# A change to a kernel

A Trainium2 kernel in raw Bass. Each change is traced through the code before it is run; then its result is given, and at the end why.

## The inputs

From the reference program:

~~~python
D_MODEL = 1024
BATCH = 1
SEQ = 1024
DEPTH = 1
DEC_BATCH = 8
DEC_SEQ = 8
PAST_LEN = 2048
PAGE_SIZE = 128
ATTN_HEADS = 8
HEAD_DIM = 64
ATTN_WIDTH = ATTN_HEADS * HEAD_DIM
N_KV_HEADS = 2
KV_GROUP = ATTN_HEADS // N_KV_HEADS
IDX_HEADS = 8
IDX_DIM = 64
INDEX_TOPK = 256
ROPE_THETA = 500000.0
Q_BLOCK = 128
CONV_CH = D_MODEL - ATTN_WIDTH
CONV_WIDTH = 31
D_FF = 4 * D_MODEL
RMS_EPS = 1e-6
LN_EPS = 1e-5
IN_SIZES = (ATTN_WIDTH, N_KV_HEADS * HEAD_DIM, N_KV_HEADS * HEAD_DIM,
            IDX_HEADS * IDX_DIM, IDX_DIM, IDX_HEADS, CONV_CH, CONV_CH)
D_IN = sum(IN_SIZES)
kernel_name = 'hymba_conformer_dsa_decoder_step'
_drawn_inputs = setup_inputs
def setup_inputs(seed: int = 0) -> dict:
    key = jax.random.key(seed)
    ks = jax.random.split(key, 24)
    n_pages = PAST_LEN // PAGE_SIZE
    n_used = DEC_BATCH * n_pages
    n_pool = n_used + n_used // 4
    nrm = jax.random.normal
    f32 = jnp.float32
    page_table = jax.random.permutation(ks[0], n_pool)[:n_used].reshape(DEC_BATCH, n_pages).astype(jnp.int32)
    return {
        'x_prompt': nrm(ks[1], (BATCH, SEQ, D_MODEL), f32),
        'x_sample': nrm(ks[2], (DEC_BATCH, DEC_SEQ, D_MODEL), f32),
        'cache_k': nrm(ks[3], (DEPTH, n_pool, PAGE_SIZE, N_KV_HEADS, HEAD_DIM), f32),
        'cache_v': nrm(ks[4], (DEPTH, n_pool, PAGE_SIZE, N_KV_HEADS, HEAD_DIM), f32),
        'cache_idx_k': nrm(ks[5], (DEPTH, n_pool, PAGE_SIZE, IDX_DIM), f32),
        'state_conv': 0.5 * nrm(ks[6], (DEPTH, DEC_BATCH, CONV_WIDTH - 1, CONV_CH), f32),
        'page_table': page_table,
        'norm_mix_pre': 1.0 + 0.05 * nrm(ks[7], (DEPTH, D_MODEL), f32),
        'w_in': nrm(ks[8], (DEPTH, D_MODEL, D_IN), f32) * D_MODEL ** -0.5,
        'conv_dw_w': nrm(ks[9], (DEPTH, CONV_WIDTH, CONV_CH), f32) * CONV_WIDTH ** -0.5,
        'conv_dw_b': 0.02 * nrm(ks[10], (DEPTH, CONV_CH), f32),
        'conv_ln_g': 1.0 + 0.05 * nrm(ks[11], (DEPTH, CONV_CH), f32),
        'conv_ln_b': 0.02 * nrm(ks[12], (DEPTH, CONV_CH), f32),
        'w_out': nrm(ks[13], (DEPTH, ATTN_WIDTH + CONV_CH, D_MODEL), f32) * (ATTN_WIDTH + CONV_CH) ** -0.5,
        'norm_mix_post': 1.0 + 0.05 * nrm(ks[14], (DEPTH, D_MODEL), f32),
        'norm_mlp_pre': 1.0 + 0.05 * nrm(ks[15], (DEPTH, D_MODEL), f32),
        'w_up': nrm(ks[16], (DEPTH, D_MODEL, D_FF), f32) * D_MODEL ** -0.5,
        'w_down': nrm(ks[17], (DEPTH, D_FF, D_MODEL), f32) * D_FF ** -0.5,
        'norm_mlp_post': 1.0 + 0.05 * nrm(ks[18], (DEPTH, D_MODEL), f32),
    }
def setup_inputs(seed=0):
    import zlib
    import numpy as np
    out = dict(_drawn_inputs(seed))
    spreads = {}
    factors = {'conv_ln_b': 3.777}
    for name, (base, spread) in spreads.items():
        noise = np.random.default_rng([zlib.crc32(name.encode()), seed]).standard_normal(out[name].shape)
        drawn = base * np.exp(spread * noise) if base else spread * noise
        out[name] = __import__('jax').numpy.asarray(drawn.astype(out[name].dtype))
    for name, factor in factors.items():
        out[name] = (out[name] * factor).astype(out[name].dtype)
    return out
~~~

## The kernel

This version passes the check below. Parts that the changes do not touch are left out, as marked.

~~~python
from contextlib import ExitStack
import numpy as np
import concourse.bass as bass
from concourse import mybir
F32 = mybir.dt.float32
BF16 = mybir.dt.bfloat16
U32 = mybir.dt.uint32
I32 = mybir.dt.int32
ALU = mybir.AluOpType
ACT = mybir.ActivationFunctionType
AX_X = mybir.AxisListType.X
P = 128
D = 1024
KC = D // P
SEQ = 1024
NB = 8
NT = 8
T = SEQ + NB * NT
RT = SEQ // P + 1
PAST = 2048
PAGE = 128
NPG = PAST // PAGE
RUN = PAST // P
# ... lines 24 to 26 left out
NKV = 2
# ... lines 28 to 30 left out
CC = CCH // P
# ... lines 32 to 46 left out
TCH = ((0, 384), (384, 384), (768, T - 768))
# ... lines 48 to 62 left out
PH = 8
# ... lines 64 to 66 left out
XP = (HIST + 2 + SEQ) // PH
XS = (HIST + 2 + NT) // PH
XT = XP + NB * XS
XRUN = XT - XS + 1
XO = T // PH
STEPS = 5
# ... lines 73 to 78 stand in the diff
        bank = [ps[:, i, :] for i in range(8)]
        def sb_in(stack, name, shape, dt=F32):
            return stack.enter_context(nc.sbuf_tensor(name, shape, dt))
        def sem(name):
            return whole.enter_context(nc.semaphore(name))
        m = {}
        m["by_channel"] = nc.dram_tensor("by_channel", (P, CC, PH, XT), F32).ap()
        m["by_time"] = nc.dram_tensor("by_time", (P, CC, PH, XO), F32).ap()
        m["identf"] = sb_in(whole, "identf", [P, P])
        with ExitStack() as normed:
            m["xhiA"] = sb_in(normed, "xhiA", [P, CC, T], mybir.dt.float32r)
        m["moT"] = sb_in(whole, "moT", [P, KC, T])
        m["gvec"] = sb_in(whole, "gvec", [P, 2 * KC + CC * 3])
# ... lines 92 to 99 stand in the diff
                m["kiH"] = sb_in(indexer, "kiH", [P, T], F32R)
                m["kiL"] = sb_in(indexer, "kiL", [P, T], F32R)
            m["qT"] = sb_in(qkv, "qT", [P, GRP, T])
            m["mask"] = sb_in(qkv, "mask", [P, MK_COLS], BF16)
            m["up"] = sb_in(qkv, "up", [P, NCG, XT])
            m["kT"] = sb_in(qkv, "kT", [P, T])
# ... lines 106 to 109 left out
            with ExitStack() as weights:
                w0 = sb_in(weights, "w0", [P, KC, 512])
# ... lines 112 to 130 left out
def phase_project(nc, st, sem, sb_in, ps, bank, m, a, out):
    identf, hT, wslot, gvec, neghalf = m["identf"], m["hT"], m["w"], m["gvec"], m["neghalf"]
    NPAIR = NB // 2
# ... lines 134 to 174 left out
    s_z = sem("p_z")
# ... lines 176 to 187 left out
    s_kt = sem("p_kt")
    s_ke = sem("p_ke")
    s_s = sem("p_s")
# ... lines 191 to 221 left out
    with nc.Block() as block:
# ... lines 223 to 250 left out
        def _(pool):
# ... lines 252 to 266 left out
            def braid_pages(pr):
                pool.wait_ge(s_pg, 32 * (pr + 1))
                if pr >= 1:
                    pool.wait_ge(s_kt, NPG // 4 * pr)
# ... lines 271 to 285 left out
            def rotate(u):
# ... lines 287 to 299 left out
                nc.gpsimd.tensor_tensor(x1, t[0], t[1], ALU.subtract).then_inc(s_ro, 1)
# ... lines 301 to 315 left out
        def _(act):
# ... lines 317 to 328 left out
            def take_z(u):
                g, i = units[u]
                n = rows_of(i)
                act.wait_ge(s_z, u + 1)
# ... lines 333 to 340 left out
                nc.scalar.copy(z[0:n, u % 2, 0:GRP_COLS[g]], src[0:n, 0:GRP_COLS[g]]).then_inc(s_ze, 1)
            def take_pages(e):
                act.wait_ge(s_kt, e + 1)
                pr, q = e // (NPG // 4), e % (NPG // 4)
                nc.scalar.copy(kiS[pr][:, q * 512:(q + 1) * 512], bank[2 + e % 2]).then_inc(s_ke, 1)
# ... lines 346 to 353 left out
            for k, (i, h) in enumerate(steps):
# ... lines 355 to 357 left out
                act.wait_ge(s_s, k + 1)
# ... lines 359 to 361 left out
            for q, (c, s, n, pr) in enumerate(ssteps):
                k = len(steps) + q
                act.wait_ge(s_s, k + 1)
# ... lines 365 to 370 left out
        def _(pe):
# ... lines 372 to 386 left out
            def project(u):
# ... lines 388 to 396 left out
                last.then_inc(s_z, 1)
# ... lines 398 to 415 left out
            def turn_pages(e):
# ... lines 417 to 423 left out
                last.then_inc(s_kt, 1)
            pe.wait_ge(s_pad, 1)
            for k, (i, h) in enumerate(steps):
# ... lines 427 to 434 left out
                last.then_inc(s_s, 1)
            pe.wait_ge(s_ke, NPAIR * NPG // 4)
            pe.wait_ge(s_set, 2 + NPAIR)
# ... lines 438 to 447 left out
            for q, (c, s, n, pr) in enumerate(ssteps):
                k = len(steps) + q
                pe.wait_ge(s_r, k - 3 if q >= 4 else len(steps))
                keys = kiS[pr][:, s:s + n] if s < PAST else kiN[:, pr, :]
                nc.tensor.matmul(bank[4 + q % 4][:, 0:n], bqi[:, pr, :, :, :].rearrange("p a h t -> p (a h t)"),
                                 keys, start=True, stop=True).then_inc(s_s, 1)
# ... lines 454 to 457 left out
        def _(dve):
# ... lines 459 to 497 left out
                    last = nc.vector.tensor_copy(m["kT"][:, cols], src[:, 1, :])
# ... lines 499 to 511 left out
            nc.vector.tensor_tensor(wtmp[:], bank[W_EVENT % 2][:, 0:NPAIR * NH].rearrange("p (r h) -> p r h", r=NPAIR),
                                    hsel[:].unsqueeze(1).broadcast_to([P, NPAIR, NH]), ALU.mult).then_inc(s_set, 1)
# ... lines 514 to 536 left out
            for c, (s, n) in enumerate(key_chunks(KEYS)):
                dve.wait_ge(s_sw, NPAIR * (c + 1))
# ... lines 539 to 543 left out
def phase_select(nc, st, sem, sb_in, ps, bank, m, a, out):
    identf, hT, wslot, gvec = m["identf"], m["hT"], m["w"], m["gvec"]
    kT, kH, kL = m["kT"], m["kH"], m["kL"]
    moT, mask, maskS, scoresS = m["moT"], m["mask"], m["maskS"], m["scoresS"]
    up, by_channel, by_time = m["up"], m["by_channel"], m["by_time"]
# ... lines 549 to 607 left out
    s_qh = m["s_qh"] = sem("s_qh")
    s_ql = m["s_ql"] = sem("s_ql")
    s_iw = sem("s_iw")
    s_ow = m["s_ow"] = sem("s_ow")
# ... lines 612 to 625 left out
    s_z = sem("s_z")
# ... lines 627 to 661 left out
    with nc.Block() as block:
        @block.sync
        def _(sp):
# ... lines 665 to 701 left out
            for c in range(2):
                for r in range(PH):
                    sp.dma_start(by_time.rearrange("(q h) c o x -> c o h q x", q=PH)[c, PH - 1 - r],
                                 up[r * CG:(r + 1) * CG, c * PH:(c + 1) * PH, 0:XO]).then_inc(s_ow, 16)
            sp.wait_ge(s_ow, 16 * 2 * PH)
# ... lines 707 to 710 left out
        def _(pool):
# ... lines 712 to 733 left out
            def diagonal(g):
                if g == WS:
                    pool.wait_ge(s_z, RT)
# ... lines 737 to 742 left out
            def rotate(i):
# ... lines 744 to 757 left out
                nc.gpsimd.tensor_tensor(x1, t[0], t[1], ALU.subtract).then_inc(s_ro, 1)
# ... lines 759 to 775 left out
            pool.wait_ge(s_z, RT)
# ... lines 777 to 779 left out
        def _(act):
# ... lines 781 to 797 left out
            def take_q(i):
                n = rows_of(i)
                act.wait_ge(s_z, i + 1)
                if i >= 3:
                    act.wait_ge(s_tq, i - 2)
                nc.scalar.copy(z[0:n, i % 3, :], bank[2 + EVENTS.index(("q", i)) % 6][0:n, 0:QC]).then_inc(s_ze, 1)
            def take_u(q):
# ... lines 805 to 812 left out
                nc.scalar.copy(ua[:, q % 2, 0:w], bank[b0][:, 0:w]).then_inc(s_g, 1)
            def take_conv(k):
# ... lines 815 to 819 left out
                nc.scalar.copy(up[:, g0:g0 + ng, SEQ // PH:XO], late).then_inc(s_ce, 1)
# ... lines 821 to 835 left out
            nc.scalar.copy(tail[0:HIST, 0, :], bank[0][0:HIST, :]).then_inc(s_te, 1)
            act.wait_ge(s_tr, HEV + 2)
            nc.scalar.copy(tail[0:SROWS, 1, :], bank[1][0:SROWS, :]).then_inc(s_te, 1)
# ... lines 839 to 859 left out
            for kv in range(NKV):
                for half in (kv, 1 - kv):
                    nc.scalar.copy(kH[half * HD:(half + 1) * HD, kv, :], kT[kv * HD:(kv + 1) * HD, 0:SEQ]).then_inc(s_kh, 1)
            act.wait_ge(s_tqe, RT)
            for r in range(2):
                i = SEQ // P - 1 - r
                for kv in range(NKV):
                    rows = slice(kv * HD, (kv + 1) * HD)
                    nc.scalar.copy(qS[rows, r, kv, :, :], qT[rows, :, i * P:(i + 1) * P]).then_inc(s_qh, 1)
# ... lines 869 to 871 left out
        def _(pe):
# ... lines 873 to 917 left out
            def project_q(e, i):
# ... lines 919 to 923 left out
                last.then_inc(s_z, 1)
# ... lines 925 to 947 left out
        def _(dve):
# ... lines 949 to 1045 left out
            for r in range(2):
                i = SEQ // P - 1 - r
                for kv in range(NKV):
                    rows, low = slice(kv * HD, (kv + 1) * HD), slice((1 - kv) * HD, (2 - kv) * HD)
                    dve.wait_ge(s_qh, NKV * r + kv + 1)
                    nc.vector.tensor_tensor(qS[low, r, kv, :, :], qT[rows, :, i * P:(i + 1) * P],
                                            qS[rows, r, kv, :, :], ALU.subtract).then_inc(s_ql, 1)
def phase_attend(nc, st, sem, sb_in, ps, bank, m, a, out):
    gvec, neghalf = m["gvec"], m["neghalf"]
    conv = m["moT"][:, CC:KC, :]
    identf, moT, mask, maskS = m["identf"], m["moT"], m["mask"], m["maskS"]
# ... lines 1057 to 1062 stand in the diff
    mx = sb_in(st, "mx", [P, 4])
    rsum = sb_in(st, "rsum", [P, 2, NH])
    rsmall = sb_in(st, "rsmall", [P, 2, NH])
    rinv = sb_in(st, "rinv", [P, NH * HD])
    page_row = m["page_row"]
    kpage = sb_in(st, "kpage", [P, 2, RUN * P])
    vpage0 = sb_in(st, "vpage0", [P, 2, RUN * P])
    kpT = sb_in(st, "kpT", [P, 2, PAST])
    vnew = sb_in(st, "vnew", [NT, NB, P])
    bq = sb_in(st, "bq", [P, NB, NKV, GRP, NT])
    probS = sb_in(st, "probS", [P, KEYS])
    late = sb_in(st, "late", [P, 2 * NKV * SEQ])
    sm = sb_in(st, "sm", [P, 3, NPAIR])
    aoS = sb_in(st, "aoS", [P, 2, P])
    ones = sb_in(st, "ones", [P, P])
# ... lines 1078 to 1088 stand in the diff
    probST = late[:, 0:NST].rearrange("p (j t) -> p j t", t=P)
    gate = late[:, NST:NST + CC * 384].rearrange("p (c t) -> p c t", c=CC)
    ln_wide = [bank[1 + 2 * (n % 2)][:, 0:384] for n in range(len(TCH))]
    ln_var = [bank[1 + 2 * (n % 2)][:, 384:384 + RT] for n in range(len(TCH))]
    s_c = sem("a_c")
    s_vn = sem("a_vn")
    s_z = sem("a_z")
    s_bq = sem("a_bq")
    s_kp = [sem(f"a_kp{i}") for i in range(2)]
    s_vp = [sem(f"a_vp{i}") for i in range(2)]
    s_s = sem("a_s")
    s_m = sem("a_m")
# ... lines 1101 to 1103 left out
    s_o = sem("a_o")
    s_ri = sem("a_ri")
    s_am = sem("a_am")
    s_kt = sem("a_kt")
    s_ke = sem("a_ke")
    s_ss = sem("a_ss")
# ... lines 1110 to 1113 left out
    s_so = sem("a_so")
# ... lines 1115 to 1122 left out
    s_var = sem("a_var")
    s_ve = sem("a_ve")
    s_rs = sem("a_rs")
    s_dg = sem("a_dg")
    s_bc = sem("a_bc")
# ... lines 1128 to 1133 stand in the diff
    WIDE = NH + LAG
    LOOPS = NHD + LAG + 2
    VAL = LAG + 2
    turns, wide_turn = [], []
    for j in range(LOOPS):
        if LAG <= j < NHD + LAG:
# ... lines 1140 to 1154 left out
    ln_step = lambda j, after: (j - LNJ - after) // 7 if (j - LNJ - after) % 7 == 0 and 0 <= (j - LNJ - after) // 7 < len(TCH) else None
    with nc.Block() as block:
        @block.sync
        def _(sp):
            for c in range(2, 4):
                for r in range(PH):
                    sp.dma_start(by_time.rearrange("(q h) c o x -> c o h q x", q=PH)[c, PH - 1 - r],
                                 up[r * CG:(r + 1) * CG, c * PH:(c + 1) * PH, 0:XO]).then_inc(s_ow, 16)
            sp.dma_start(ones[:], a["ones"]).then_inc(s_c, 16)
            sp.wait_ge(s_ow, 16 * 4 * PH)
            sp.dma_start(conv[:, 2:4, :].rearrange("p c (o x) -> p c o x", o=PH), m["by_time"][:, 2:4, :, :]
# ... lines 1166 to 1171 stand in the diff
                pool.indirect_dma_start(out=dst, out_offset=None,
                                        in_=cache.rearrange("a (q r) c -> (a q) (r c)", r=RUN),
                                        in_offset=bass.IndirectOffsetOnAxis(ap=page_row[:, b:b + 1], axis=0)
                                        ).then_inc(s, 16)
            def split_query(r):
                i = heads[r * NH][0]
                if r >= 2:
                    pool.wait_ge(s_s, NH * (r - 1))
                for kv in range(NKV):
                    rows = slice(kv * HD, (kv + 1) * HD)
                    nc.gpsimd.tensor_copy(qS[rows, r % 2, kv, :, :], qT[rows, :, i * P:(i + 1) * P]).then_inc(s_qh, 1)
                for kv in range(NKV):
                    rows, low = slice(kv * HD, (kv + 1) * HD), slice((1 - kv) * HD, (2 - kv) * HD)
# ... lines 1185 to 1201 stand in the diff
                r = rows_of(tiles[-1])
                if r < P:
# ... lines 1204 to 1208 left out
                                        ALU.pow).then_inc(s_rs, 1)
            for r in range(2, NBLK):
# ... lines 1211 to 1216 stand in the diff
            def load_keys(pr):
# ... lines 1218 to 1231 stand in the diff
                j, b0, nb = turns[e]
                act.wait_ge(s_t, e + 1)
                if j >= 4:
                    act.wait_ge(s_o, j // 2 - 1)
                nc.scalar.copy(probT[:, j // 2 % 2, j % 2, b0:b0 + nb, :],
                               bank[4 + e % 2].rearrange("p (b t) -> p b t", t=P)[:, 0:nb, :]).then_inc(s_e, 1)
            def take_wide(r):
                act.wait_ge(s_t, wide_turn[r] + 1)
                if r >= 1:
                    act.wait_ge(s_am, r)
                nc.scalar.copy(rwide[:], bank[4 + wide_turn[r] % 2]).then_inc(s_e, 1)
            def squares(n):
                t0, w = TCH[n]
                act.wait_ge(s_cen, n + 1)
                if n >= 1:
                    act.wait_ge(s_var, n)
                nc.scalar.activation(sq[:, :, 0:w], conv[:, :, t0:t0 + w], ACT.Square).then_inc(s_sq, 1)
            for j in range(LOOPS):
                if j < NHD:
                    i, g, kv = heads[j]
                    n = P * (i + 1)
                    act.wait_ge(s_m, j + 1)
# ... lines 1254 to 1256 left out
                    nc.scalar.activation(prob[:, j % 4, 0:n], prob[:, j % 4, 0:n], ACT.Exp, scale=-1.0,
                                         bias=mx[:, j % 4:j % 4 + 1],
                                         accum_out=rsum[:, r % 2, g * NKV + kv:g * NKV + kv + 1]).then_inc(s_p, 1)
# ... lines 1260 to 1266 left out
            def take_pages(e):
                act.wait_ge(s_kt, e + 1)
                b, q = e // (NPG // 4), e % (NPG // 4)
                if b >= 2 and q == 0:
                    act.wait_ge(s_ss, b // 2)
                nc.scalar.copy(kpT[:, b % 2, q * 512:(q + 1) * 512], bank[5 + e % 2]).then_inc(s_ke, 1)
# ... lines 1273 to 1292 left out
            for e in range(PT + 2):
                take_pages(e)
# ... lines 1295 to 1301 stand in the diff
                    for e in range(PT * (k + 2), PT * (k + 3)):
                        take_pages(e)
                if k < len(TCH):
                    swish(k)
        @block.tensor
        def _(pe):
            def scores(j):
                i, g, kv = heads[j]
                if j % NH == 0:
                    pe.wait_ge(s_ql, 2 * (j // NH + 1))
                if j >= 2:
                    pe.wait_ge(s_m, j - 1)
# ... lines 1314 to 1318 left out
                last.then_inc(s_s, 1)
# ... lines 1320 to 1329 left out
            def values(pair, b0, b1):
                i, g, _ = heads[2 * pair]
                r = pair // GRP
                if b0 == 0:
                    pe.wait_ge(s_e, head_turns[2 * pair + 1][-1] + 1)
                    if g == 0 and r >= 2:
                        pe.wait_ge(s_am, r - 1)
# ... lines 1337 to 1341 left out
                if b0 < b1 == i + 1:
                    last.then_inc(s_o, 1)
# ... lines 1344 to 1351 left out
            def channel_sums(n):
# ... lines 1353 to 1355 left out
                pe.wait_ge(s_m, LNB * NH - 1 + n % 2)
# ... lines 1357 to 1362 left out
            def row_squares(n):
# ... lines 1364 to 1369 left out
                last.then_inc(s_var, 1)
# ... lines 1371 to 1392 left out
            def turn_pages(pr, half):
                for e in range(PT * pr + PT // 2 * half, PT * pr + PT // 2 * (half + 1)):
# ... lines 1395 to 1400 left out
                    for j in range(4):
                        last = nc.tensor.transpose(bank[5 + e % 2][:, j * P:(j + 1) * P],
                                                   kpage[:, b % 2, (4 * q + j) * P:(4 * q + j + 1) * P],
                                                   identf[:])
                    last.then_inc(s_kt, 1)
            def pair_scores(pr):
# ... lines 1407 to 1418 stand in the diff
                last.then_inc(s_ss, 1)
            def turn_probabilities(pr):
                pe.wait_ge(s_sp, pr + 1)
                pe.wait_ge(s_ke, PT * min(pr + 2, NPAIR))
                for q in range(SP_TURNS):
# ... lines 1424 to 1426 left out
                    for j in range(4 * q, min(4 * q + 4, NPG + 1)):
                        w = P if j < NPG else NT
# ... lines 1429 to 1431 left out
            def pair_values(pr):
                pe.wait_ge(s_se, SP_TURNS * (pr + 1))
                pe.wait_ge(s_vp[pr % 2], 16 * 2 * (pr // 2 + 1))
                if pr >= 1:
                    pe.wait_ge(s_sn, pr)
# ... lines 1437 to 1443 stand in the diff
                last.then_inc(s_so, 1)
            pe.wait_ge(s_e, len(turns))
            pe.wait_ge(s_am, NBLK - 1)
            for half in range(2):
                turn_pages(0, half)
            pe.wait_ge(s_m, NHD)
            pe.wait_ge(s_bq, 2)
            pair_scores(0)
            pe.wait_ge(s_am, NBLK)
            pe.wait_ge(s_vn, 16 * NB)
            for half in range(2):
# ... lines 1455 to 1469 left out
        def _(dve):
# ... lines 1471 to 1478 left out
            def place(r):
                i = heads[r * NH][0]
                dve.wait_ge(s_e, wide_turn[r] + 1)
                dve.wait_ge(s_o, GRP * (r + 1))
                nc.vector.tensor_tensor(moT[:, 0:GRP, i * P:(i + 1) * P],
                                        bank[6 + r % 2].rearrange("p (g t) -> p g t", t=P),
                                        rwide[:].rearrange("p (g t) -> p g t", t=P), ALU.mult).then_inc(s_am, 1)
# ... lines 1486 to 1499 left out
            def variance(n):
                dve.wait_ge(s_var, n + 1)
# ... lines 1502 to 1517 left out
            for j in range(NHD + 6):
                if j < NHD:
                    i, g, kv = heads[j]
                    n = P * (i + 1)
                    dve.wait_ge(s_s, j + 1)
# ... lines 1523 to 1526 left out
                    nc.vector.tensor_tensor_reduce(
# ... lines 1528 to 1530 left out
                        accum_out=mx[:, j % 4:j % 4 + 1]).then_inc(s_m, 1)
# ... lines 1532 to 1543 left out
            dve.wait_ge(s_z, 1)
            for kv in range(NKV):
                rows = slice(kv * HD, (kv + 1) * HD)
                nc.vector.tensor_copy(bq[rows, :, kv, :, :].rearrange("p b g t -> p g b t"),
                                      qT[rows, :, SEQ:T].rearrange("p g (b t) -> p g b t", t=NT)).then_inc(s_bq, 1)
            def swish_product(n):
                t0, w = TCH[n]
                for c in range(CC):
                    q = n * CC + c
# ... lines 1553 to 1558 stand in the diff
                                        AX_X, ALU.max, negate=True).then_inc(s_sm, 1)
            maximum(0)
            for k in range(NPAIR):
                for q in range(SP_TURNS):
                    e = SP_TURNS * k + q
                    dve.wait_ge(s_st, e + 1)
                    if q == 0 and k >= 1:
                        dve.wait_ge(s_so, k)
                    if e == 0:
                        dve.wait_ge(s_o, NHD // NKV)
                    nj = min(4, NPG + 1 - 4 * q)
                    w = P if nj > 1 else NT
# ... lines 1571 to 1576 stand in the diff
                    swish_product(k - 1)
                dve.wait_ge(s_sp, k + 1)
                nc.vector.reciprocal(sm[:, 2, k:k + 1], sm[:, 1, k:k + 1]).then_inc(s_sx, 1)
                dve.wait_ge(s_sx, k + 1)
                dve.wait_ge(s_so, k + 1)
# ... lines 1582 to 1584 left out
                for kv in range(NKV):
                    rows = slice(kv * HD, (kv + 1) * HD)
                    src = bank[7][rows, P:2 * P].rearrange("p (b k g t) -> p b k g t", b=2, k=NKV, g=GRP)
                    dst = moT[rows, 0:GRP, SEQ + 2 * k * NT:SEQ + 2 * (k + 1) * NT].rearrange(
                        "p g (b t) -> p b g t", b=2)
                    nc.vector.tensor_copy(dst, src[:, :, kv, :, :]).then_inc(s_sf, 1)
def phase_out_mlp(nc, st, sem, sb_in, ps, bank, m, a, out):
    identf, moT, gvec, neghalf, xhiA = m["identf"], m["moT"], m["gvec"], m["neghalf"], m["xhiA"]
    F32R = mybir.dt.float32r
# ... lines 1594 to 1606 stand in the diff
        hlo = sb_in(hidden, "hlo", [P, FG, T], F32R)
        rel = sb_in(hidden, "rel", [P, 3, 384])
        wraw1 = sb_in(hidden, "wraw1", [P, D])
    sb_in(st, "wo_room", [P, KC * 2 * D])
    x2 = sb_in(st, "x2", [P, RT, D])
    xlo = sb_in(st, "xlo", [P, KC, T], F32R)
    with ExitStack() as rows:
        hrow3 = sb_in(rows, "hrow3", [P, D])
        y3 = sb_in(rows, "y3", [P, 2, D])
        gpost3 = sb_in(rows, "gpost3", [P, D])
    xhiC = sb_in(st, "xhiC", [P, KC - CC, T], F32R)
    wraw0 = sb_in(st, "wraw0", [P, D])
    stat = sb_in(st, "stat", [P, 3, 3, RT])
    wraw = [wraw0, wraw1]
    late_w = xlo[:].rearrange("p k t -> p (k t)")[:, 0:8 * D // 2].rearrange("p (j s n) -> p j s n", j=2, s=2)
    spare = moT[:, CC:KC, :].rearrange("p c t -> p (c t)")
    hrow = spare[:, 0:2 * D].rearrange("p (s n) -> p s n", s=2)
    gpost = spare[:, 2 * D:3 * D]
# ... lines 1625 to 1637 stand in the diff
    s_o = sem("o_o")
    s_q = sem("o_q")
# ... lines 1640 to 1679 left out
    def both(i):
        b = 2 * (i % 3)
        return ps[:, b:b + 2, :].rearrange("p b n -> p (b n)")
# ... lines 1683 to 1702 left out
        else:
            eng.wait_ge(s_dn, g * DNS + 2 * NTC * (j - FG + 1))
# ... lines 1705 to 1715 stand in the diff
            def load(raw, s, src, w):
                sp.dma_start(raw[:].rearrange("p (k n) -> p k n", n=w), src).then_inc(s, 16)
            load(wraw0, s_raw[0], up[:, :, 0:P], P)
            sp.wait_ge(s_wlo, 1)
            load(wraw0, s_raw[0], up[:, :, P:2 * P], P)
            sp.wait_ge(s_cl, RT)
            sp.dma_start(gpost, a["g_mix_post"]).then_inc(s_g, 16)
            def body(g, first, last):
                for j in range(2 if first else 0, UPG):
# ... lines 1725 to 1727 left out
                    elif first and j == 3:
                        sp.wait_ge(s_o, RT)
# ... lines 1730 to 1750 left out
        def _(pool):
            def low(n, j, slot_of, last=False):
# ... lines 1753 to 1756 left out
                nc.gpsimd.tensor_tensor(wlo_of(j, last), raw[:], whi_of(j, last), ALU.subtract).then_inc(s_wlo, 1)
            events = [0]
            def inverse_rms(i, k, s_in, s_out_):
                n = rows_of(i)
                pool.wait_ge(s_in, i + 1 + (RT if k == 2 else 0))
                nc.gpsimd.tensor_scalar(stat[0:n, k, 1, i:i + 1], stat[0:n, k, 0, i:i + 1], 1.0 / D, RMS_EPS,
                                        ALU.mult, ALU.add).then_inc(s_v, 1)
                events[0] += 1
# ... lines 1765 to 1774 stand in the diff
                r = rows_of(s)
                pool.wait_ge(s_n, s + 1)
# ... lines 1777 to 1792 left out
        def _(act):
            def high(g, j, slot_of, last=False):
# ... lines 1795 to 1802 left out
                nc.scalar.copy(whi_of(j, last), raw[:]).then_inc(s_whi, 1)
            def high_next(g, j, first, last):
                high(g + (j + 2) // UPG, (j + 2) % UPG, (g, j, first, last), last and j + 2 < UPG)
            def conv_high(i):
                nc.scalar.copy(in_time(xhiC, i), by_phase(i)).then_inc(s_ch, 1)
            def attn_high(i):
# ... lines 1809 to 1826 stand in the diff
                r = rows_of(i)
                act.wait_ge(s_x2, i + 1)
# ... lines 1829 to 1833 left out
            def rows_high(i):
                r = rows_of(i)
                for half in range(2):
                    act.wait_ge(s_tm, 2 * i + half + 1)
                    dst = (xhiA, xhiC)[half]
                    nc.scalar.copy(dst[:, :, cols(i)], htmp[:, half, :, 0:r]).then_inc(s_thi, 1)
            act.wait_ge(s_cl, RT)
            for s in range(RT + 2):
                if 1 <= s <= RT:
                    second(s - 1)
                if s < RT:
                    r = rows_of(s)
                    act.wait_ge(s_o, s + 1)
# ... lines 1847 to 1852 left out
                if s == RT - 1:
                    act.wait_ge(s_o, RT)
# ... lines 1855 to 1857 left out
            def hid_high(g, p, first):
# ... lines 1859 to 1861 left out
                nc.scalar.copy(hhi[:, f, t0:t0 + w], rel[:, p % 3, 0:w]).then_inc(s_hhi, 1)
# ... lines 1863 to 1887 left out
        def _(pe):
            def product(o, wparts, xparts, first, last):
                (wh, wl), (xh, xl) = wparts, xparts
                nc.tensor.matmul(o, wh, xh, start=first, stop=False)
                nc.tensor.matmul(o, wh, xl, start=False, stop=False)
                return nc.tensor.matmul(o, wl, xh, start=False, stop=last)
            def weights(j, k, col, width, last=False):
                s = slice(k * width + col, k * width + col + P)
                return whi_of(j, last)[:, s], wlo_of(j, last)[:, s]
            def out_rows(i):
# ... lines 1898 to 1913 stand in the diff
                pe.wait_ge(s_hr, i + 1)
                for half in range(2):
                    if i >= 1:
                        pe.wait_ge(s_tm, 2 * i + half - 1)
                    for c in range(4):
                        k = 4 * half + c
                        last = nc.tensor.transpose(bank[6 + half][:, c * P:c * P + r],
# ... lines 1921 to 1961 left out
            def final_rows(i):
                r = rows_of(i)
                pe.wait_ge(s_ad, (NG - 1) * DNS + KC * (i // 3 + 1))
# ... lines 1965 to 1973 left out
        def _(dve):
            def conv_low(i):
                dve.wait_ge(s_ch, i + 1)
                nc.vector.tensor_tensor(in_time(xlo[:, CC:KC, :], i), by_phase(i), in_time(xhiC, i),
                                        ALU.subtract).then_inc(s_cl, 1)
# ... lines 1979 to 1997 stand in the diff
                if s >= 2:
                    i, r = s - 2, rows_of(s - 2)
                    for half in range(2):
                        dve.wait_ge(s_t, 2 * i + half + 1)
                        if i >= 1:
                            dve.wait_ge(s_tlo, 2 * i + half - 1)
                        nc.vector.tensor_tensor(htmp[:, half, :, 0:r],
                                                bank[6 + half].rearrange("p (c t) -> p c t", c=4)[:, :, 0:r],
                                                gvec[:, KC + 4 * half:KC + 4 * half + 4].unsqueeze(2).broadcast_to([P, 4, r]),
# ... lines 2007 to 2015 left out
                if s >= 2:
                    i, r = s - 2, rows_of(s - 2)
                    for half in range(2):
                        dve.wait_ge(s_thi, 2 * i + half + 1)
                        ks = slice(4 * half, 4 * half + 4)
                        nc.vector.tensor_tensor(xlo[:, ks, cols(i)], htmp[:, half, :, 0:r],
                                                (xhiA, xhiC)[half][:, :, cols(i)], ALU.subtract).then_inc(s_tlo, 1)
            def hid_low(g, p, first):
# ... lines 2024 to 2026 left out
                nc.vector.tensor_tensor(hlo[:, f, t0:t0 + w], rel[:, p % 3, 0:w], hhi[:, f, t0:t0 + w],
                                        ALU.subtract).then_inc(s_hlo, 1)
# ... lines 2029 to 2074 left out
    for pr in range(NB // 2):
# ... lines 2076 to 2103 left out
def kernel(**inputs):
# ... lines 2105 to 2111 left out
    w_out = g["w_out"][0]
# ... lines 2113 to 2147 left out
~~~

## The check

Each version is built for the chip and then run in the instruction-level simulator with its race detector on. The run must end, and the outputs must be finite and agree with the reference within bounds. A version can fail by a data race, a semaphore race, a deadlock, NaN or inf, wrong values, a read of memory that it has not written, or a refusal by the build. The simulator fills memory that was never written with NaN and refuses most reads of bytes that still belong to an earlier tile.

## Change 1, to the kernel above

~~~diff
--- before.py
+++ after.py
@@ -73,6 +73,7 @@
 CONV_BANK = 3
 NSET = len(SEL_BLOCKS) + 1
 QS_COLS = 2 * NKV * GRP * P
+WO_AT = (2, 3, 6, 7, 0, 1, 4, 5)
 def build(nc, a, out):
     with ExitStack() as whole:
         ps = whole.enter_context(nc.psum_tensor("ps", [P, 8, 512], F32))
@@ -92,8 +93,15 @@
         m["page_row"] = sb_in(whole, "page_row", [P, NB], I32)
         m["page_rep"] = sb_in(whole, "page_rep", [P, 2 * NB], I32)
         m["neghalf"] = sb_in(whole, "neghalf", [P, 1])
+        F32R = mybir.dt.float32r
+        with ExitStack() as product:
+            m["whi"] = sb_in(product, "whi", [P, 2, D], F32R)
+            m["wlo"] = sb_in(product, "wlo", [P, 2, D], F32R)
+            m["wo"] = sb_in(product, "wo", [P, KC, 2, D], F32R)
+        with ExitStack() as product:
+            m["vpage1"] = sb_in(product, "vpage1", [P, 2, RUN * P])
+            m["wo_raw"] = sb_in(product, "wo_raw", [P, KC, 2, D])[:, :, 1, :]
         with ExitStack() as qkv:
-            F32R = mybir.dt.float32r
             with ExitStack() as indexer:
                 m["qi_even"] = sb_in(indexer, "qi_even", [P, NH // 2, T], F32R)
                 m["qi_odd"] = sb_in(indexer, "qi_odd", [P, NH // 2, T], F32R)
@@ -1057,6 +1065,7 @@
     kH, kL, s_ow, s_co = m["kH"], m["kL"], m["s_ow"], m["s_co"]
     qS, s_qh, s_ql, up, by_time = m["qS"], m["s_qh"], m["s_ql"], m["up"], m["by_time"]
     qT, kT, v, repb = m["qT"], m["kT"], m["v"], m["repb"]
+    wo, wo_raw, whi, wlo = m["wo"], m["wo_raw"], m["whi"], m["wlo"]
     NPAIR = NB // 2
     NBLK = SEQ // P
     F32R = mybir.dt.float32r
@@ -1078,11 +1087,11 @@
     lnv = sb_in(st, "lnv", [P, 2, RT])
     rwide = sb_in(st, "rwide", [P, GRP * P])
     spread = sb_in(st, "spread", [P, 3, P])
+    knew = sb_in(st, "knew", [P, NB * NT])
     LNJ = 4 * NH + 1
     LNB = NBLK // 2
     sq = mask[:, MK_OFF[LNB]:MK_OFF[LNB] + 2 * CC * 384].bitcast(F32).rearrange("p (c t) -> p c t", c=CC)
-    vpage1 = up[:].rearrange("p g x -> p (g x)")[:, 0:2 * RUN * P].rearrange("p (b n) -> p b n", b=2)
-    vpage = [vpage0, vpage1]
+    vpage = [vpage0, m["vpage1"], vpage0, kpage]
     prob = kpT[:].rearrange("p s n -> p (s n)").rearrange("p (s n) -> p s n", n=SEQ)
     probT = late[:].rearrange("p (s k b t) -> p s k b t", s=2, k=NKV, b=NBLK)
     NST = (NPG + 1) * P
@@ -1128,6 +1137,11 @@
     s_nm = sem("a_nm")
     s_y = sem("a_y")
     s_done = sem("a_done")
+    s_wo = [sem(f"a_wo{i}") for i in range(2)]
+    s_oh = sem("a_oh")
+    s_ol = m["s_ol"] = sem("a_ol")
+    s_ah = m["s_ah"] = sem("a_ah")
+    s_al = m["s_al"] = sem("a_al")
     heads = [(i, g, kv) for i in reversed(range(NBLK)) for g in range(GRP) for kv in range(NKV)]
     NHD = len(heads)
     LAG = 3
@@ -1166,6 +1180,26 @@
                          ).then_inc(s_co, 16)
             for b in range(NB):
                 sp.dma_start(vnew[:, b, :], v[b * NT:(b + 1) * NT, RT - 1, :]).then_inc(s_vn, 16)
+            wo_rows = a["w_out"].rearrange("(k p) n -> k p n", p=P)
+            def load_out(q, s):
+                sp.dma_start(wo_raw[:, WO_AT[q], :], wo_rows[q]).then_inc(s, 16)
+            load_out(0, s_wo[0])
+            load_out(1, s_wo[0])
+            sp.wait_ge(s_s, NHD)
+            load_out(2, s_wo[1])
+            load_out(3, s_wo[1])
+            sp.wait_ge(s_oh, 2)
+            sp.wait_ge(s_m, NHD)
+            sp.wait_ge(s_var, len(TCH))
+            sp.wait_ge(s_o, NHD // NKV)
+            sp.wait_ge(s_vn, 16 * NB)
+            sp.wait_ge(s_z, 2)
+            sp.wait_ge(s_bq, NKV)
+            for q in range(4, 7):
+                load_out(q, s_wo[0])
+            sp.wait_ge(s_oh, 4)
+            sp.wait_ge(s_ss, NPAIR)
+            load_out(7, s_wo[1])
         @block.gpsimd
         def _(pool):
             def load(cache, dst, b, s):
@@ -1185,17 +1219,22 @@
                     pool.wait_ge(s_qh, NKV * r + kv + 1)
                     nc.gpsimd.tensor_tensor(qS[low, r % 2, kv, :, :], qT[rows, :, i * P:(i + 1) * P],
                                             qS[rows, r % 2, kv, :, :], ALU.subtract).then_inc(s_ql, 1)
+            def split_out(q, s, n):
+                pool.wait_ge(s, n)
+                nc.gpsimd.tensor_copy(wo[:, WO_AT[q], 0, :], wo_raw[:, WO_AT[q], :]).then_inc(s_oh, 1)
+                pool.wait_ge(s_oh, q + 1)
+                nc.gpsimd.tensor_tensor(wo[:, WO_AT[q], 1, :], wo_raw[:, WO_AT[q], :], wo[:, WO_AT[q], 0, :],
+                                        ALU.subtract).then_inc(s_ol, 1)
             nc.gpsimd.memset(bq[:], 0.0).then_inc(s_z, 1)
+            nc.gpsimd.tensor_copy(knew[:], kT[:, SEQ:T]).then_inc(s_z, 1)
             for b in range(2):
                 load(a["cache_k"], kpage[:, b, :], b, s_kp[b])
-            for b in range(4):
-                if b == 2:
-                    pool.wait_ge(s_ow, 16 * 4 * PH)
-                load(a["cache_v"], vpage[b // 2][:, b % 2, :], b, s_vp[b // 2])
+            for b in range(2):
+                load(a["cache_v"], vpage[0][:, b, :], b, s_vp[0])
             for b in range(2):
                 pool.wait_ge(s_kp[b], 16)
-                pool.wait_ge(s_vp[b], 32)
-            pool.wait_ge(s_z, 1)
+            pool.wait_ge(s_vp[0], 32)
+            pool.wait_ge(s_z, 2)
             def inverse_sigma(n):
                 pool.wait_ge(s_ve, n + 1)
                 tiles = ln_tiles[n]
@@ -1211,6 +1250,10 @@
                 if r >= 6:
                     pool.wait_ge(s_rs, r - 5)
                 split_query(r)
+                if r < 4:
+                    pool.wait_ge(s_ql, NKV * (r + 1))
+                    split_out(r - 2, s_wo[0], 32)
+                    pool.wait_ge(s_ol, r - 1)
                 if r >= 5:
                     pool.wait_ge(s_ql, NKV * (r + 1))
                     inverse_sigma(r - 5)
@@ -1218,14 +1261,24 @@
                 for b in (2 * pr, 2 * pr + 1):
                     pool.wait_ge(s_kt, NPG // 4 * (b - 1))
                     load(a["cache_k"], kpage[:, b % 2, :], b, s_kp[b % 2])
+            def load_values(pr):
+                for b in (2 * pr, 2 * pr + 1):
+                    load(a["cache_v"], vpage[pr][:, b % 2, :], b, s_vp[pr % 2])
             load_keys(1)
-            for k in range(NPAIR):
-                if 1 <= k < NPAIR - 1:
-                    pool.wait_ge(s_so, k)
-                    for b in (2 * k + 2, 2 * k + 3):
-                        load(a["cache_v"], vpage[(k + 1) % 2][:, b % 2, :], b, s_vp[(k + 1) % 2])
-                if k + 2 < NPAIR:
-                    load_keys(k + 2)
+            pool.wait_ge(s_bq, NKV)
+            load_values(1)
+            load_keys(2)
+            split_out(2, s_wo[1], 32)
+            split_out(3, s_wo[1], 32)
+            pool.wait_ge(s_so, 1)
+            load_values(2)
+            load_keys(3)
+            split_out(4, s_wo[0], 80)
+            split_out(5, s_wo[0], 80)
+            pool.wait_ge(s_kt, NB * NPG // 4)
+            load_values(3)
+            split_out(6, s_wo[0], 80)
+            split_out(7, s_wo[1], 48)
         @block.scalar
         def _(act):
             def take_turn(e):
@@ -1295,7 +1348,15 @@
             exponentials(0)
             for e in range(PT + 2, 2 * PT):
                 take_pages(e)
+            def attn_high(i):
+                act.wait_ge(s_am, NBLK)
+                act.wait_ge(s_so, 2)
+                nc.scalar.copy(whi[:, 0, i * CC * P:(i + 1) * CC * P].rearrange("p (c t) -> p c t", c=CC),
+                               moT[:, 0:CC, i * P:(i + 1) * P]).then_inc(s_ah, 1)
             for k in range(NPAIR):
+                if k == 2:
+                    attn_high(0)
+                    attn_high(1)
                 if k + 1 < NPAIR:
                     exponentials(k + 1)
                 if k + 2 < NPAIR:
@@ -1407,12 +1468,14 @@
                 pe.wait_ge(s_ke, PT * (pr + 1))
                 if pr >= 1:
                     pe.wait_ge(s_sp, pr)
+                else:
+                    pe.wait_ge(s_z, 2)
                 for c, (s, n) in enumerate(key_chunks(KEYS)):
                     nc.tensor.matmul(bank[c][:, 0:n], repb[:, pr, :], maskS[:, s:s + n], start=True, stop=False,
                                      skip_group_check=True)
                     for b2 in range(2):
                         b = 2 * pr + b2
-                        keys = kpT[:, b2, s:s + n] if s < PAST else kT[:, SEQ + b * NT:SEQ + (b + 1) * NT]
+                        keys = kpT[:, b2, s:s + n] if s < PAST else knew[:, b * NT:(b + 1) * NT]
                         last = nc.tensor.matmul(bank[c][b2 * HD:(b2 + 1) * HD, 0:n],
                                                 bq[:, b, :, :, :].rearrange("p k g t -> p (k g t)"), keys,
                                                 start=False, stop=True, skip_group_check=True)
@@ -1437,7 +1500,7 @@
                 for j in range(NPG + 1):
                     w = P if j < NPG else NT
                     for b2 in range(2):
-                        vals = vpage[pr % 2][:, b2, j * P:(j + 1) * P] if j < NPG else vnew[:, 2 * pr + b2, :]
+                        vals = vpage[pr][:, b2, j * P:(j + 1) * P] if j < NPG else vnew[:, 2 * pr + b2, :]
                         last = nc.tensor.matmul(bank[7][b2 * HD:(b2 + 1) * HD, 0:P],
                                                 probST[0:w, j, b2 * HD:(b2 + 1) * HD], vals,
                                                 start=(j == 0), stop=(j == NPG))
@@ -1553,6 +1616,12 @@
                     dve.wait_ge(s_y, q + 1)
                     y = conv[:, c, t0:t0 + w]
                     nc.vector.tensor_tensor(y, y, gate[:, q % CC, 0:w], ALU.mult).then_inc(s_done, 1)
+            def attn_low(i):
+                dve.wait_ge(s_ah, i + 1)
+                nc.vector.tensor_tensor(wlo[:, 0, i * CC * P:(i + 1) * CC * P].rearrange("p (c t) -> p c t", c=CC),
+                                        moT[:, 0:CC, i * P:(i + 1) * P],
+                                        whi[:, 0, i * CC * P:(i + 1) * CC * P].rearrange("p (c t) -> p c t", c=CC),
+                                        ALU.subtract).then_inc(s_al, 1)
             def maximum(k):
                 dve.wait_ge(s_ss, k + 1)
                 nc.vector.tensor_reduce(sm[:, 0, k:k + 1], ps[:, 0:5, :].rearrange("p b n -> p (b n)")[:, 0:KEYS],
@@ -1571,6 +1640,9 @@
                     nc.vector.tensor_copy(probST[0:w, 4 * q:4 * q + nj, :],
                                           bank[5 + e % 2].rearrange("p (b t) -> p b t", t=P)[0:w, 0:nj, :]
                                           ).then_inc(s_se, 1)
+                if k == 2:
+                    attn_low(0)
+                    attn_low(1)
                 if k + 1 < NPAIR:
                     maximum(k + 1)
                 if k >= 1:
@@ -1594,13 +1666,8 @@
     FG = 4
     NG = FF // P // FG
     NTC = len(TCH)
-    WQ = [4, 5, 6, 7, 0, 1, 2, 3]
-    whi = sb_in(st, "whi", [P, 2, D], F32R)
-    wlo = sb_in(st, "wlo", [P, 2, D], F32R)
-    with ExitStack() as project:
-        wo = sb_in(project, "wo", [P, KC, 2, D], F32R)
-    with ExitStack() as project:
-        wo_raw = sb_in(project, "wo_raw", [P, KC, 2, D])[:, :, 1, :]
+    whi, wlo, wo = m["whi"], m["wlo"], m["wo"]
+    sb_in(st, "w_room", [P, 2 * 2 * D])
     with ExitStack() as hidden:
         acc0 = sb_in(hidden, "acc0", [P, CC, T])
         hhi = sb_in(hidden, "hhi", [P, FG, T], F32R)
@@ -1625,13 +1692,9 @@
     htmp = spare[:, 3 * D:4 * D].rearrange("p (s c t) -> p s c t", s=2, c=4)
     s_g = sem("o_g")
     s_x = sem("o_x")
-    s_wo = [sem(f"o_wo{i}") for i in range(2)]
-    s_oh = sem("o_oh")
-    s_ol = [sem(f"o_ol{i}") for i in range(2)]
+    s_ol, s_ah, s_al = m["s_ol"], m["s_ah"], m["s_al"]
     s_ch = sem("o_ch")
     s_cl = sem("o_cl")
-    s_ah = sem("o_ah")
-    s_al = sem("o_al")
     s_raw = [sem(f"o_raw{i}") for i in range(2)]
     s_whi = sem("o_whi")
     s_wlo = sem("o_wlo")
@@ -1705,11 +1768,8 @@
     with nc.Block() as block:
         @block.sync
         def _(sp):
-            wo_rows = a["w_out"].rearrange("(k p) n -> k p n", p=P)
             up = a["w_up"].rearrange("(k p) n -> p k n", p=P)
             dn = a["w_down"].rearrange("(c p) n -> p c n", p=P)
-            for q, k in enumerate(WQ):
-                sp.dma_start(wo_raw[:, q, :], wo_rows[k]).then_inc(s_wo[q // 4], 16)
             for i in range(RT):
                 r = rows_of(i)
                 sp.dma_start(x2[0:r, i, :], a["x"][i * P:i * P + r, :]).then_inc(s_x, 16)
@@ -1765,10 +1825,6 @@
                 pool.wait_ge(s_v, events[0])
                 nc.gpsimd.tensor_tensor(stat[0:n, k, 2, i:i + 1], stat[0:n, k, 1, i:i + 1], neghalf[0:n, :],
                                         ALU.pow).then_inc(s_out_, 1)
-            for q in range(0, KC, 2):
-                pool.wait_ge(s_oh, q + 1)
-                nc.gpsimd.tensor_tensor(wo[:, q, 1, :], wo_raw[:, q, :], wo[:, q, 0, :],
-                                        ALU.subtract).then_inc(s_ol[0], 1)
             low(0, 0, None)
             for s in range(RT):
                 inverse_rms(s, 0, s_q, s_r)
@@ -1809,18 +1865,7 @@
                 if i >= 2:
                     act.wait_ge(s_o, i - 1)
                 nc.scalar.copy(ring(whi, i), moT[:, 0:CC, cols(i)]).then_inc(s_ah, 1)
-            def out_high(q):
-                act.wait_ge(s_wo[q // 4], 16 * 4)
-                nc.scalar.copy(wo[:, q, 0, :], wo_raw[:, q, :]).then_inc(s_oh, 1)
-            conv_high(0)
-            attn_high(0)
-            for q in range(4):
-                out_high(q)
-            conv_high(1)
-            attn_high(1)
-            for q in range(4, KC):
-                out_high(q)
-            for i in range(2, RT):
+            for i in range(RT):
                 conv_high(i)
             high(0, 0, None)
             def second(i):
@@ -1898,16 +1943,17 @@
                 r = rows_of(i)
                 if i >= 3:
                     pe.wait_ge(s_n, i - 2)
-                pe.wait_ge(s_cl, i + 1)
                 pe.wait_ge(s_al, i + 1)
+                pe.wait_ge(s_ol, KC)
                 for half in range(2):
                     s = slice(half * 512, (half + 1) * 512)
-                    for q, k in enumerate(WQ):
-                        if i == 0 and half == 0:
-                            pe.wait_ge(s_ol[q % 2], q // 2 + 1)
+                    for k in range(KC):
+                        if half == 0 and k == CC:
+                            pe.wait_ge(s_cl, i + 1)
                         xh = xhiC[:, k - CC, cols(i)] if k >= CC else ring(whi, i)[:, k, :]
                         xl = xlo[:, k, cols(i)] if k >= CC else ring(wlo, i)[:, k, :]
-                        last = product(both(i)[0:r, s], (xh, xl), (wo[:, q, 0, s], wo[:, q, 1, s]), q == 0, q == KC - 1)
+                        last = product(both(i)[0:r, s], (xh, xl), (wo[:, WO_AT[k], 0, s], wo[:, WO_AT[k], 1, s]),
+                                       k == 0, k == KC - 1)
                 last.then_inc(s_o, 1)
             def turn_rows(i):
                 r = rows_of(i)
@@ -1979,19 +2025,7 @@
             def attn_low(i):
                 dve.wait_ge(s_ah, i + 1)
                 nc.vector.tensor_tensor(ring(wlo, i), moT[:, 0:CC, cols(i)], ring(whi, i), ALU.subtract).then_inc(s_al, 1)
-            def out_low(q):
-                dve.wait_ge(s_oh, q + 1)
-                nc.vector.tensor_tensor(wo[:, q, 1, :], wo_raw[:, q, :], wo[:, q, 0, :],
-                                        ALU.subtract).then_inc(s_ol[1], 1)
-            conv_low(0)
-            attn_low(0)
-            out_low(1)
-            out_low(3)
-            conv_low(1)
-            attn_low(1)
-            out_low(5)
-            out_low(7)
-            for i in range(2, RT):
+            for i in range(RT):
                 conv_low(i)
             dve.wait_ge(s_g, 16)
             for s in range(RT + 2):
~~~

### Trace

1. The hunks in order.
- `WO_AT` maps weight chunk k to a slot.
- Build: `whi`, `wlo`, `wo`, then `vpage1` and `wo_raw`, enter two closed stacks before `qkv`, so all overlay `qkv`.
- Attend setup: `knew` is added, `vpage` becomes a list of four, and semaphores `s_wo`, `s_oh`, `s_ol`, `s_ah`, `s_al` move here.
- Sync: eight `load_out` DMAs with waits.
- Pool: `split_out`, the `knew` copy, a reordered key and value load sequence.
- Scalar and vector: `attn_high` and `attn_low` for tiles 0 and 1 at k == 2.
- PE: new keys from `knew`, values from `vpage[pr]`.
- Out phase: placeholder `w_room`, removed weight load and split, new waits in `out_rows`.

2. Overlay map, in bytes from the `qkv` base. `whi` is 0-8192, `wlo` 8192-16384, and `wo` slot s starts at 16384+8192s, hi then lo, 4096 each. `vpage1` is 2*16*128*4 = 16384, exactly `whi` plus `wlo`, and `wo_raw` is the lo half of each slot. The `indexer` stack closes, so `qT` is 0-17408. If the mask holds 128*(1+...+8) = 4608 bf16 columns (consistent with `sq` fitting after `MK_OFF[4]`), it is 17408-26624. `up` is 32*172*4 = 22016, to 48640. `kT` is 48640-52992. The next four allocations are left out.

3. Chunks 0 and 1 go to slots 2 and 3, 32768-49152: `up`, plus `kT` columns 0:128. Is `up` still being read? Sync first passes `sp.wait_ge(s_ow, 16 * 4 * PH)`, all stores out of `up`. The printed readers of prompt `kT` are the `kH` copies in the earlier phase. Pool writes hi only after `s_wo[0]` reaches 32. Closed on the printed lines.

4. Chunks 2 and 3 go to slots 6 and 7, 65536-81920, after `sp.wait_ge(s_s, NHD)`. That wait suits `kH`, `kL` and `qS`, read by the score matmuls. Which tensors lie there is in left-out lines.

5. Chunks 4, 5, 6 go to slots 0, 1, 4: the `qT` tail, mask with `sq`, `up`, `kT` and 52992-57344. Waits: `s_m` NHD for the mask, `s_var` 3 for the squares in `sq`, `s_o` 32 and `s_vn` 128 for `v`, `s_z` 2 for the `kT` tail now held in `knew`, `s_bq` 2 for `qT`. Pool's own `qT` reads end with the r = 7 pass, which waits `s_ql`. Chunk 7, slot 5, adds `s_ss` 4, the last use of `repb` and `maskS`. Each printed owner has a wait.

6. Weight semaphores. `s_wo[0]` reaches 32, then 80 with three more DMAs; sync waits `s_oh` 2 first, which pool raises only after its wait for 32. `s_wo[1]` reaches 32, then 48, behind `s_oh` 4. `split_out` runs q = 0 to 7 in order, so `s_oh` q+1 names its own copy, and `s_ol` ends at 8 = KC. The lo subtraction writes the bytes of its own raw input, after waiting for hi. Closed.

7. `s_z`: memset raises 1, the `knew` copy raises 2; the vector engine waits 1 for `bq`, and PE waits 2 before using `knew`. Could the copy's increment satisfy the wait for 1? The Trainium skill on the GPSIMD engine warns that consecutive Pool instructions are no barrier between cores, yet an instruction completes only when all eight are done. Each core takes its share of the memset before its share of the copy, so the copy cannot complete first. Both increments come from one queue, in order. Closed.

8. `vpage1` against `qT`. `load_values(1)` follows pool's `s_bq` 2 and all its `split_query` work. Pair 1 reads it under `s_vp[1]` 32. Then `attn_high` overwrites bytes 0-4096 and `attn_low` 8192-12288; the scalar queue waits `s_so` 2, the end of `pair_values(1)`, and the vector engine follows through `s_ah`. `s_am` 8 also precedes the `moT` read. Closed.

9. Other value slots. Pair 2 reuses `vpage0` after `s_so` 1. Pair 3 uses `kpage` after `s_kt` 32, that is 8*4 groups of four transposes, every key page turned. Pair 3 waits `s_vp[1]` 64. Can its increments meet pair 1's wait for 32? The old code held that load behind `s_so` 2; now the barrier is only `s_kt` 32, so safety needs PE to pass `pair_values(1)`'s wait before it finishes `turn_pages(3, 1)`. The PE loop that orders these is left out. The `half` argument lets one half of the turns fall on each side of `pair_values`, in which case the wait comes first; this stays the open point.

10. Deadlock. Pool at r = 2 and 3 waits for chunks 0 and 1, which sync issues without depending on scores. Later, `load_keys(2)` waits `s_kt` 12 and 16, from `turn_pages(1)`, whose pages are already requested. Then `s_so` 1 needs `vpage0`, loaded at the start. `load_keys(3)` needs `s_kt` 20 and 24 from pair 2's pages. `split_out(4)` needs sync's attention waits, none of which depends on a later pool instruction: `inverse_sigma` is done in the r loop. `s_kt` 32 needs pair 3's keys, requested before. `split_out(7)` needs `s_ss` 4, from PE without pair 3's values. No cycle among the printed lines.

11. Scalar and vector at k = 2. `attn_high` waits `s_so` 2, and `pair_values(1)` needs pair 1's probabilities, produced before k = 2. The vector engine reaches `attn_low` after pair 2's turns, whose exponentials ran at scalar k = 1. Its wait for `s_ah` 2 does not block `attn_high`. Closed.

12. Out phase. `w_room` of 16384 bytes reserves `whi` and `wlo`, and `wo_room` covers the same 65536 bytes as `wo`, provided `st` starts at the common base. `s_ah` and `s_al` carry 2 in, and the old code also counted from tile 0. PE waits `s_al` i+1, `s_ol` 8, and `s_cl` at k == CC before the conv operands. Chunk k uses `WO_AT[k]`, the slot written. `attn_high` writes 512 columns per tile in row 0; the `ring` definition is left out, so agreement is not visible.

13. Space: `knew` adds 256 bytes per partition; the full total cannot be formed.

14. Ranking. No printed line gives a certain fault. The riskiest access is pair 3's load on `s_vp[1]`: a semaphore race only if PE finishes the last key turns before `pair_values(1)`. Next come the unseen owners under slots 4 to 7. Each printed overlay is closed by a wait, most tellingly `act.wait_ge(s_so, 2)` for `whi` over `vpage1`. The forecast is a pass, with moderate doubt.

Verdict before the run: it passes the check (chance of passing: 66 in 100).

### Result

The version passed the check. It also gave the right result on a Trainium2 chip.

## Why change 1 passed

A near version failed with a data race:

~~~text
RaceCondition: Serialization hazard (Pool instruction with Q7 core 0 reading SBUF partitions 64-79 then Pool instruction with Q7 core 4 reading SBUF partitions 64-79): the earlier instruction is Pool instruction #261 and engine Pool is only synchronized with Pool instructions through #259 when the current instruction issues; two Q7 cores both reading, or both writing, the same 16 SBUF partitions at the same time can corrupt data and hang the Pool engine (seen on trn2 hardware). Make the Pool engine wait for the earlier instruction's completion before it issues the current one.
Earlier instruction:
[cut]
~~~

From that version to this one:

~~~diff
--- before.py
+++ after.py
@@ -1252,5 +1252,7 @@
                 split_query(r)
                 if r < 4:
+                    pool.wait_ge(s_ql, NKV * (r + 1))
                     split_out(r - 2, s_wo[0], 32)
+                    pool.wait_ge(s_ol, r - 1)
                 if r >= 5:
                     pool.wait_ge(s_ql, NKV * (r + 1))
~~~

The easiest place to break was the Pool queue at r = 2 and 3, where `split_out` was put between `split_query` calls. `split_query` works on 64-row slices such as `qS[low, ...]`, so its operands can start at partition 64; `split_out` works on all 128 partitions. Cores are counted from an operand's start partition, so core 0 serves partitions 64-79 in the first and core 4 serves them in the second.

`pool.wait_ge(s_ql, NKV * (r + 1))` before `split_out` holds the full-width copy until both half-partition subtractions have completed. `pool.wait_ge(s_ol, r - 1)` after it holds the next `split_query` until the full-width subtraction has completed: s_ol is 1 after r = 2 and 2 after r = 3.

The near version lacks exactly these two lines. Its message names core 0 reading 64-79, then core 4 reading 64-79, with the earlier instruction not waited for. That direction fits a `split_query` subtraction followed by the `split_out` copy, so the `s_ql` wait is likely the missing one; the pair is not named. The rule comes from the message: Pool must wait for the earlier instruction's completion. The later `split_out` calls come after the r = 7 pass, whose own `pool.wait_ge(s_ql, NKV * (r + 1))`, present in both versions, holds Pool until the last `split_query` subtraction has completed. The second wait's own failure was not run.

The trace in hindsight. The forecast was right, but no step tested the hazard that the near version met. Step 6 comes nearest: it checks `s_oh` and `s_ol` totals and omits the two Pool waits around `split_out`. Step 7 uses the core argument only for memset and `knew`, both full-width from partition 0.

Recounted: `s_wo[0]` 32 then 80, `s_wo[1]` 32 then 48, `s_kt` 32, `vpage1` 16384 bytes.

Steps 2, 4, 9, 12 and 13 leaned on left-out lines; step 2 also guessed the mask size. The pass settles, for the simulator, step 9's `s_vp[1]` doubt and the unseen owners under slots 4 to 7.

To carry over. When full-partition Pool compute is put between Pool instructions on operands starting at partition 64, check for a completion wait on each side, since different Q7 cores then serve the same 16 partitions.
